# A change to a kernel

A Trainium2 kernel in raw Bass. Each change is traced through the code before it is run; then its result is given, and at the end why.

## The inputs

From the reference program:

~~~python
D_MODEL = 1024
BATCH = 1
SEQ = 512
DEPTH = 1
D_MIX = D_MODEL
D_MLSTM = D_MIX // 2
D_POOL = D_MIX - D_MLSTM
N_MLSTM_HEADS = 4
HEAD_DIM = D_MLSTM // N_MLSTM_HEADS
POOL_WINDOWS = (2, 4, 8, 16)
N_POOL_GROUPS = len(POOL_WINDOWS)
POOL_GROUP_DIM = D_POOL // N_POOL_GROUPS
N_DIRS = 2
N_GATE_COLS = N_DIRS * 2 * N_MLSTM_HEADS
D_IN_PROJ = 4 * D_MLSTM + N_GATE_COLS + D_POOL
D_FF = 4 * D_MODEL
CHUNK = 128
EPS = 1e-6
SSD_EXPAND = 2
D_INNER = SSD_EXPAND * D_MODEL
SSD_HEAD_DIM = 64
SSD_HEADS = D_INNER // SSD_HEAD_DIM
SSD_GROUPS = 4
SSD_HEADS_PER_GROUP = SSD_HEADS // SSD_GROUPS
SSD_STATE = 128
SSD_CONV = 4
SSD_CHUNK = 128
SSD_CONV_DIM = D_INNER + 2 * SSD_GROUPS * SSD_STATE
MLA_HEADS = 16
MLA_Q_LORA = 256
MLA_KV_LORA = 128
MLA_NOPE = 64
MLA_ROPE = 32
MLA_QK_DIM = MLA_NOPE + MLA_ROPE
MLA_V_DIM = 64
MLA_WIDTH = MLA_HEADS * MLA_V_DIM
ROPE_THETA = 10000.0
ATTN_Q_BLOCK = 128
D_FF_2 = 2816
FFN_CONV = 3
NORM_EPS = 1e-6
OFF_Z = D_INNER
def setup_inputs(seed=0):
    out = dict(first_inputs(seed))
    for name, value in second_inputs(seed + 1).items():
        if name != "x":
            out[name + "_2"] = value
    return out
def setup_inputs(seed=0):
    import zlib
    import numpy as np
    out = dict(_drawn_inputs(seed))
    spreads = {}
    factors = {'b_igate': 8.0,
     'g_head': 4.433,
     'norm_mix_g_2': 3.298,
     'conv_ssd_b_2': 4.123,
     'ssd_norm_g_2': 19.63,
     'q_a_norm_g_2': 8.0,
     'kv_a_norm_g_2': 8.0,
     'q_norm_g_2': 8.0,
     'k_norm_g_2': 8.0,
     'gate_b_2': 8.0,
     'norm_ffn_g_2': 11.54,
     'conv_ffn_b_2': 12.9,
     'd_skip_2': 42.096}
    for name, (base, spread) in spreads.items():
        noise = np.random.default_rng([zlib.crc32(name.encode()), seed]).standard_normal(out[name].shape)
        drawn = base * np.exp(spread * noise) if base else spread * noise
        out[name] = __import__('jax').numpy.asarray(drawn.astype(out[name].dtype))
    for name, factor in factors.items():
        out[name] = (out[name] * factor).astype(out[name].dtype)
    return out
~~~

## The kernel

This version passes the check below. Parts that the changes do not touch are left out, as marked.

~~~python
import numpy as np
import concourse.bass as bass
import concourse.mybir as mybir
P = 128
S = 512
D = 1024
KT = D // P
TOK = S // P
EPS = 1e-6
H1, DH = 4, 128
G1 = 36
WINDOWS = (2, 4, 8, 16)
SSD_H, SSD_P, SSD_G, XS_T, BC_T, TAPS = 32, 64, 4, 16, 8, 4
QH, QK, NOPE, ROPE, VD = 16, 96, 64, 32, 64
HU = 8
# ... lines 16 to 37 left out
SLAB0, SLABS, FREED, PLACE, _freed, _freed_wide = {}, {}, {}, [], 0, 2
for _name, _whole, _first, _n in PLAN:
# ... lines 40 to 42 left out
        FREED[_name], _freed_wide = _freed_wide, _freed_wide + _n
    elif _name not in OWN_BANKS:
        FREED[_name], _freed = _freed, _freed + 2 * _n
# ... lines 46 to 49 left out
for _name, _n in [("c", 8), ("b_ada", 48), ("g_mix", 8), ("gate_bias", 1), ("g_head", 4), ("pool_scale", 4),
                  ("g_ffn", 8), ("g_final", 8), ("g_mix2", 8), ("conv_w", 96), ("conv_b", 24), ("dt_bias", 1),
                  ("a_log", 1), ("d_skip", 16), ("ssd_g", 16), ("qa_g", 2), ("kva_g", 1),
# ... lines 53 to 56 left out
def build(nc, x_d, slabs_d, ada_d, cols_d, gate_w_d, pool_w_d, consts_d, inv_d, rope_d, qkg_d, out_d):
# ... lines 58 to 60 left out
    K = 1024
    def at(name, shape, dt, offset):
        return nc.alloc_sbuf_tensor_at(name, [P] + shape, dt, offset=base + offset)
# ... lines 64 to 70 left out
    Z = A + 106 * K
# ... lines 72 to 76 left out
    ident16, causal16 = mask16[:, 0, :], mask16[:, 1, :]
# ... lines 78 to 83 left out
    pick = at("pick", [32], f32r, Z + 4928)
# ... lines 85 to 95 left out
    ada_chunk = [at(f"ada_chunk_{n}", [2048], f32, place) for n, place in enumerate(ADA_AT)]
    ada_sum = [at(f"ada_sum_{n}", [2048], f32, place) for n, place in enumerate((SUM1, SUM2))]
# ... lines 98 to 129 left out
    h3_hi, h3_lo = h3[:, 0:KT, :], h3[:, KT:, :]
# ... lines 131 to 135 left out
    xdt = at("xdt", [TOK, SSD_H * SSD_P], f32, 64 * K)
    cpad = at("cpad", [2, S + 4], f32, 0)
    cacc = at("cacc", [2, S], f32, 4 * K + 256)
    sm = at("sm", [1280], f32, A + 88 * K)
    p2 = [at(f"p2_{n}", [1280], f32, off) for n, off in enumerate((A + 93 * K, A + 98 * K, 0, 5 * K))]
    drow = at("drow", [4, S], f32, A + 88 * K)
# ... lines 142 to 147 stand in the diff
    zt = at("zt", [S], f32, A + 54 * K)
    rs_g = at("rs_g", [SSD_G, S], f32, A + 97 * K)
    sq_l = at("sq_l", [3, S], f32, 8 * K + 256)
    rs_l = at("rs_l", [2, S], f32, A + 99 * K)
    ys_hi = at("ys_hi", [XS_T, S], f32r, 64 * K)
    ys_lo = at("ys_lo", [XS_T, S], f32r, A)
# ... lines 154 to 160 left out
    tt = [at(f"tt_{n}", [HU, QK], f32, place) for n, place in enumerate((A + 48 * K, A + 51 * K, 80 * K))]
    tsq = [at(f"tsq_{n}", [HU, QK], f32, place) for n, place in enumerate((12 * K, 83 * K))]
# ... lines 163 to 174 left out
    p3 = [at(f"p3_{n}", [1280], f32, place) for n, place in enumerate((80 * K, A + 48 * K))]
# ... lines 176 to 186 left out
    banks = [nc.alloc_psum_tensor(f"bank{n}", [P, S], f32) for n in range(8)]
    sems = {}
    def sem(name):
        if name not in sems:
            sems[name] = nc.alloc_semaphore(name)
        return sems[name]
    def col(name, n=0, first=0, rows=P):
        return cols[first:first + rows, bass.ds(COLS[name] + n, 1)]
# ... lines 195 to 201 left out
        def tell(self, ins, name, value):
            ins.then_inc(sem(name), 1)
            self.eng.wait_ge(sem(name), value)
    def spans(back):
        out, used = [], 0
        for j in range(TOK):
            lo, hi = (0, P * (j + 1)) if back else (P * j, S)
            out.append((j, lo, hi, used))
            used += hi - lo
        return out
    def paired(back):
        out, used = [], 0
        for j in (1, 0, 2, 3) if back else (0, 1, 3, 2):
            lo, hi = (0, P * (j + 1)) if back else (P * j, S)
            out.append((j, lo, hi, used))
            used += hi - lo
        return out
    def score_rows(back):
        return ((4, 0, 256), (3, 256, 768), (2, 768, 1280)) if back else ((2, 0, 512), (3, 512, 1024), (4, 1024, 1280))
    def diagonals(a, back):
        first, wide = (P, a[:, 2 * P:]) if back else (7 * P, a[:, 0:8 * P])
        wide = wide.rearrange("p (r c) -> p r c", r=2)
        near = a[:, first:first + 2 * P].rearrange("p (r c) -> p r c", r=2)
        far = wide[:, :, 3 * P:] if back else wide[:, :, 0:P]
        return far, near
    pool_banks, turn_banks = [banks[n] for n in (2, 3, 5, 6)], [banks[n] for n in (7, 2, 3, 5)]
    group_banks, latent_banks = [banks[n] for n in (2, 3, 4, 7)], [banks[n] for n in (5, 6)]
    def group_total(g):
        return xbc[:, XS_T + g, :]
    def group_square(pair):
        return xbc[:, XS_T + (SSD_G if pair % 4 else 0) + pair // 4, :]
    def score_place(j):
# ... lines 234 to 240 stand in the diff
    def unit_product(eng, n):
        if n % 4 == 3 and n != 11:
            eng.wait_ge(sem("tile_done"), 2 * (UQ_AT + (UKV_AT,))[min(n // 4, 2)] + 2)
        else:
            eng.wait_ge(sem("unit_done"), n + 1 - (n > 3) - (n > 7))
    def width(n):
        return UQ_COLS if n in UQ_AT else SLAB
    block = nc.Block()
    with block:
        @block.sync
        def _(sp):
# ... lines 252 to 256 left out
            for n in range(N_SLABS):
# ... lines 258 to 266 left out
                if n == SLAB0["xbc"] + 1:
                    sp.wait_ge(sem("bank_free_wide"), FREED["ff2b"] + KT)
                    sp.dma_start(spill_x, x[:]).then_inc(sem("x_spilled"), 16)
                if n >= SLOTS:
                    sp.wait_ge(sem("tile_done"), 2 * (n - SLOTS) + 2)
                if n == SLAB0["mla"] + 3:
                    sp.wait_ge(sem("p3_made"), TOK * QH)
                    sp.wait_ge(sem("x_spilled"), 16)
# ... lines 275 to 288 left out
        def _(act):
            do = Steps(act, "act_step")
            n_sq, n_root = 0, 0
            def fn(out, in_, f, **kw):
                return act.activation(out, in_, f, **kw)
            def tile_ready(name, t):
                act.wait_ge(sem("tile_done"), 2 * SLAB0[name] + t + 1)
            def free(ins, name, t):
                do.tell(ins, "bank_free", FREED[name] + t + 1)
            def weight_head(n):
# ... lines 299 to 301 left out
                do.tell(fn(w_hi[:, n % SLOTS, 0:width(n)], raw[:, n % SLOTS, 0:width(n)], ACT.Copy), "w_head", n + 1)
# ... lines 303 to 309 left out
            def root(buf, totals=None, floor=eps):
# ... lines 311 to 318 left out
                if totals is None:
                    do.tell(fn(buf[:], banks[7][:], ACT.Sqrt, bias=floor), "root_ready", n_root)
                else:
                    do.tell(fn(rs_col, banks[7][:, 0:TOK], ACT.Sqrt, bias=floor), "root_ready", n_root)
            def root_copy(n):
                act.wait_ge(sem("root_spread"), n)
                do.tell(fn(rs[:], root_bank[:], ACT.Copy), "root_copied", n - 1)
# ... lines 326 to 328 left out
            def heads(stage, shift=None, place=h_hi):
                for k in range(KT):
# ... lines 331 to 333 left out
                    if shift is None:
                        do.tell(fn(place[:, k, :], src[:], ACT.Copy), "h_head", n)
                    else:
                        do.tell(fn(place[:, k, :], src[:], ACT.Identity, bias=mod[:, shift + k:shift + k + 1]), "h_head", n)
# ... lines 338 to 408 left out
            for n in range(2 * H1):
                exponentials1(n)
                for name, t in BESIDE[n]:
                    if name == "u":
                        act.wait_ge(sem("u_zeroed"), 1)
                        tile_ready("u", t)
                        free(fn(u[:, t, PAD:PAD + S], banks[t % 2][:], ACT.Copy), "u", t)
                    elif name == "o":
                        tile_ready("o", t)
                        act.wait_ge(sem("ada_used"), 21)
                        free(fn(og[:, t, :], banks[t % 2][:], ACT.Tanh, scale=0.5), "o", t)
# ... lines 420 to 430 left out
            def pool_head(g):
                act.wait_ge(sem("pool_done"), g + 1)
                do.tell(fn(pool_hi[:, g, :], pool_banks[g][:], ACT.Copy, scale=col("pool_scale", g)), "pool_head", g + 1)
# ... lines 434 to 436 left out
            do.tell(fn(head_scale[:], head_sums[:], ACT.Sqrt, scale=1.0 / DH, bias=eps), "head_root", 1)
# ... lines 438 to 440 left out
            for head in range(H1):
                act.wait_ge(sem("head_gated"), head + 1)
                do.tell(fn(y_hi[:, head, :], (t0, t1)[head % 2][:], ACT.Copy, scale=half_gain[:, head:head + 1]), "y_head", head + 1)
# ... lines 444 to 449 left out
            for half, name in enumerate(("ff1a", "ff1b")):
                for t in range(16):
# ... lines 452 to 454 left out
                    free(fn(relu[:, t % 2, :], banks[t % 2][:], ACT.Relu), name, t)
                    if t % 2:
                        weight_head(SLAB0[name] + t // 2 + 2)
                for n in range(8):
                    weight_head(SLAB0[name.replace("1", "2")] + n + 2)
                    if name == "ff1b":
                        unscaled_head(3, n, h_hi, gain[:, n:n + 1], ("bank_free_wide", FREED["ff2b"]))
            root(rs, totals=2, floor=eps_squared)
            act.wait_ge(sem("total_used"), 3)
            do.tell(fn(rs_x_col, banks[2][:, 0:TOK], ACT.Sqrt, bias=eps), "x_root", 1)
            weight_head(SLAB0["xbc"])
            heads(3, place=h3_hi)
            root_copy(2)
            act.wait_ge(sem("bank_free"), FREED["misc"] + 2)
            for t in (2, 3):
                tile_ready("misc", t)
                free(fn(qa[:, t, :] if t < 3 else mz[:], banks[t % 2][:], ACT.Copy), "misc", t)
            weight_head(SLAB0["xbc"] + 1)
            act.wait_ge(sem("x_spilled"), 16)
            for k in range(3):
                do.tell(fn(sq_l[:, k, :], qa[:, k, :], ACT.Square), "latent_squares", k + 1)
            def latent_roots():
                act.wait_ge(sem("latent_mean"), 2)
                for n, width in enumerate((2 * P, P)):
                    do.tell(fn(rs_l[:, n, :], latent_banks[n][:], ACT.Sqrt, scale=D / width, bias=eps), "latent_root", n + 1)
            act.wait_ge(sem("dt_negabs"), 1)
            do.tell(fn(drow[0:32, 1, :], drow[0:32, 1, :], ACT.Exp), "dt_exp", 1)
            act.wait_ge(sem("dt_onep"), 1)
            do(fn(small[0:32, 1:2], col("a_log", 0, 0, 32), ACT.Exp))
            do.tell(fn(drow[0:32, 3, :], drow[0:32, 2, :], ACT.Ln), "dt_ln", 1)
            act.wait_ge(sem("cpad_zeroed"), 1)
            def conv_in(n):
# ... lines 487 to 489 left out
                do(fn(cpad[:, n % 2, TAPS - 1:TAPS - 1 + S], banks[n % 2][:], ACT.Copy))
                free(fn(cacc[:, n % 2, :], banks[n % 2][:], ACT.Identity, scale=col("conv_w", TAPS * n + TAPS - 1), bias=col("conv_b", n)),
# ... lines 492 to 498 left out
            for n in range(XS_T + BC_T):
                if n + 1 < XS_T + BC_T:
                    conv_in(n + 1)
                conv_out(n)
                if n == 5:
                    latent_roots()
                if n == 3:
# ... lines 506 to 533 stand in the diff
                    act.wait_ge(sem("square_added"), pair - pair // 4 - 1)
                do.tell(fn(group_square(pair), xbc[:, pair, :], ACT.Square), "pair_squared", pair + 1)
            for hd in range(2):
                exponentials(hd)
            for pair in range(XS_T):
                if pair + 1 < XS_T:
                    for hd in (2 * pair + 2, 2 * pair + 3):
# ... lines 541 to 547 left out
            for g in range(SSD_G):
                act.wait_ge(sem("group_mean"), g + 1)
                do.tell(fn(rs_g[:, g, :], group_banks[g][:], ACT.Sqrt, bias=eps), "group_root", g + 1)
            for t in range(16):
# ... lines 552 to 554 left out
                free(fn(mix[:, t, :] if t < 8 else gm[:, t - 8, :], banks[t % 2][:], ACT.Sigmoid, bias=col("gate_b", t)),
# ... lines 556 to 562 left out
            do.tell(fn(nope_gain[0:NOPE, :], banks[5][0:NOPE, 0:1], ACT.Copy), "gain_ready", 1)
# ... lines 564 to 566 left out
            def query_in(n):
# ... lines 568 to 571 left out
                do.tell(fn(tt[n % 2][:, :, 0:NOPE], by_head(first, NOPE), ACT.Copy), "unit_taken", n + 1)
# ... lines 573 to 580 left out
            def value_in(n):
                c, tok = n // 4 - 2, n % 4
                do.tell(fn(v2[:, tok, S * c:S * c + S], unit_banks[n % 2][1][:], ACT.Copy), "unit_taken", n + 1)
            def unit_out(n):
                queries, c, tok = n < 8, n // 4 % 2, n % 4
                act.wait_ge(sem("heads_turned"), n + 1)
                for half in range(2):
                    h0 = 8 * c + 4 * half
                    ins = fn((q2 if queries else k2)[0:QK, h0:h0 + 4, P * tok:P * tok + P],
                             turned_banks(n)[half][0:QK, :].rearrange("p (h t) -> p h t", h=4), ACT.Copy,
                             scale=nope_gain if queries else 1.0)
# ... lines 592 to 595 left out
            def unit_root(n):
                act.wait_ge(sem("unit_summed"), n + 1)
                do.tell(fn(stat[:, n % 2, 1, :], stat[:, n % 2, 0, :], ACT.Sqrt, scale=1.0 / QK, bias=eps), "unit_root", n - 7)
            for first, slab in ((0, SSD_AT[3]), (4, SSD_AT[5])):
# ... lines 600 to 609 left out
                if first:
                    act.wait_ge(sem("unit_summed"), 8)
                    do.tell(fn(q_root[:], q_sum[:], ACT.Sqrt, scale=1.0 / QK, bias=eps), "q_root", 1)
# ... lines 613 to 621 left out
            for n in range(8, 16):
# ... lines 623 to 629 left out
                if n == 14:
                    do(fn(small[:, 3:4], small[:, 0:1], ACT.Exp))
            unit_out(15)
            for step in range(QH + 1):
                if step < QH:
# ... lines 635 to 637 left out
                    for i, lo, hi, used in spans(1):
                        act.wait_ge(sem("max_made"), TOK * hd + i + 1)
                        do.tell(fn(p3[hd % 2][:, used:used + hi], banks[i][:, 0:hi], ACT.Exp,
                                   scale=q_scale[:, TOK * (hd // HU) + i, hd % HU:hd % HU + 1],
                                   bias=mx[:, hd % 2, 1, i:i + 1], accum_out=mx[:, hd % 2, 2, i:i + 1]),
# ... lines 643 to 663 left out
            act.wait_ge(sem("bank_free"), FREED["upa"] + 2)
            for name, pairs, down, rest in (("upa", range(16), "downa", 8), ("upb", range(16, UP_T), "downb", 2)):
                for pair in pairs:
                    if pair:
                        weight_head(SLAB0[name] + pair - pairs[0] + 2)
                        for m in range(2):
# ... lines 670 to 673 left out
                            free(fn(facc[:, m, :], up_banks[pair][m][:], ACT.Identity, scale=col("convf_w", TAPS_F * tile + TAPS_F - 1),
                                    bias=col("convf_b", tile)), name, t)
# ... lines 676 to 680 left out
        def _(dve):
            do = Steps(dve, "dve_step")
            n_root = 0
            def free(ins, name, t, which="bank_free"):
                do.tell(ins, which, FREED[name] + t + 1)
# ... lines 686 to 701 left out
            def add_to_x(name, gate=None, wide=False, total=0, between=None, weighted=None, unscaled=None):
                for m in range(KT):
# ... lines 704 to 708 left out
                    if gate is None:
                        ins = dve.tensor_tensor(x[:, m, :], bank[:], x[:, m, :], ALU.add)
                    else:
                        ins = dve.scalar_tensor_tensor(x[:, m, :], bank[:], mod[:, gate + m:gate + m + 1], x[:, m, :],
                                                       ALU.mult, ALU.add)
                    free(ins, name, m, "bank_free_wide" if wide else "bank_free")
                    if total:
# ... lines 716 to 720 left out
                        else:
                            do(dve.tensor_tensor(square, x[:, m, :], x[:, m, :], ALU.mult))
                            if weighted is not None:
                                ins = dve.scalar_tensor_tensor(t0[:], square, weighted[:, m:m + 1], t0[:], ALU.mult, ALU.add)
# ... lines 725 to 728 left out
                            ins = dve.tensor_tensor(acc, acc, square, ALU.add)
# ... lines 730 to 741 left out
            def add_chunk(n):
# ... lines 743 to 746 left out
                else:
                    ins = dve.scalar_tensor_tensor(acc, ada_chunk[n][:], c_act[:, n % KT:n % KT + 1], acc, ALU.mult, ALU.add)
# ... lines 749 to 759 left out
            def modulated(stage, scale, shift=None, place=(h_hi, h_lo), slab=None):
# ... lines 761 to 775 left out
                for k in range(KT):
# ... lines 777 to 780 left out
                    if shift is None:
                        ins = dve.tensor_tensor(place[1][:, k, :], src, head, ALU.subtract)
                    else:
                        ins = dve.scalar_tensor_tensor(place[1][:, k, :], src, mod[:, shift + k:shift + k + 1], head,
# ... lines 785 to 828 left out
            total, a, top = r2, li, ge
# ... lines 830 to 848 left out
            def weighted(n):
# ... lines 850 to 856 left out
                two, two_more = diagonals(place, back)
                do(dve.tensor_tensor(two, two, keep, ALU.mult))
                do.tell(dve.tensor_tensor(two_more, two_more, keep, ALU.mult), "p1_made", n + 1)
            def normalised(n):
# ... lines 861 to 864 left out
                for half in range(2):
                    sums, two = halves[half][:, :, DH:DH + 1], slice(2 * half, 2 * half + 2)
# ... lines 867 to 870 left out
                for t in range(TOK):
                    out, num, scale = hm[:, t, head, :], halves[t // 2][:, t % 2, 0:DH], den_col[:, back, t:t + 1]
                    if back:
                        ins = dve.scalar_tensor_tensor(out, num, scale, out, ALU.mult, ALU.add)
# ... lines 875 to 906 left out
            for head in range(H1):
                scale = head_scale[:, TOK * head:TOK * head + TOK].unsqueeze(2).to_broadcast([P, TOK, DH])
# ... lines 909 to 911 left out
            def head_gated(head):
# ... lines 913 to 915 left out
                do.tell(dve.scalar_tensor_tensor((t0, t1)[head % 2][:], og[:, head, :], 1.0, turn_banks[head][:], ALU.add, ALU.mult),
# ... lines 917 to 928 left out
            do(dve.memset(pick[:].bitcast(f32), 0.0))
            do(dve.tensor_copy(pick[0:32, :], ident[0:32, 0:32]))
            do(dve.tensor_copy(pick[32:64, :], ident[32:64, 32:64]))
            do(dve.tensor_copy(mask16_made[:, 0, :], ident))
            do(dve.tensor_copy(mask16_made[:, 1, :], causal))
            do.tell(dve.tensor_copy(mask16[:], mask16_made[:]), "mask_made", 1)
# ... lines 935 to 938 left out
            add_to_x("out", GT1, total=1, between=last_third)
# ... lines 940 to 943 left out
            do(dve.tensor_scalar(square_gain, square_gain, EPS, None, ALU.add))
            for half, (up, down) in enumerate((("ff1a", "ff2a"), ("ff1b", "ff2b"))):
                for t in range(16):
                    dve.wait_ge(sem("bank_free"), FREED[up] + t + 1)
# ... lines 948 to 952 left out
                add_to_x(down, GT2, wide=True, total=2 * half, weighted=square_gain if half else None,
                         unscaled=(3, h_hi, h_lo, lambda m: twice[:, m:m + 1]) if half else None)
            modulated(3, lambda k: twice[:, k:k + 1], place=(h3_hi, h3_lo), slab=SLAB0["misc"])
            def first_tiles(name, places):
                dve.wait_ge(sem("tile_done"), 2 * SLAB0[name] + 2)
                dve.wait_ge(sem("root_copied"), n_root - 2)
                for t in range(2):
                    free(dve.tensor_tensor(places[t], first_banks[t][:], rs[:], ALU.mult), name, t)
            first_tiles("misc", [qa[:, t, :] for t in range(2)])
            weight_tail(SLAB0["xbc"] + 1)
            dve.wait_ge(sem("bank_free"), FREED["misc"] + 4)
            d0, d1, d2, d3 = (drow[0:32, n, :] for n in range(4))
            do(dve.tensor_scalar(d0, mz[0:32, :], col("dt_bias", 0, 0, 32), None, ALU.add))
            do.tell(dve.scalar_tensor_tensor(d1, d0, -1.0, d0, ALU.mult, ALU.min), "dt_negabs", 1)
            dve.wait_ge(sem("dt_exp"), 1)
            do.tell(dve.tensor_scalar(d2, d1, 1.0, None, ALU.add), "dt_onep", 1)
            do(dve.scalar_tensor_tensor(d1, d2, -1.0, d1, ALU.add, ALU.subtract))
# ... lines 970 to 973 left out
            do(dve.scalar_tensor_tensor(d0, d0, 0.0, d3, ALU.max, ALU.add))
            do(dve.tensor_scalar(d1, d0, small[0:32, 1:2], -1.0, ALU.mult, ALU.mult))
            do(dve.memset(d2, 1.0))
            do(dve.tensor_tensor_scan(acum[0:32, :], d2, d1, 0.0, ALU.mult, ALU.add))
            dve.wait_ge(sem("acum_zeroed"), 1)
            do(dve.tensor_copy(acum_parts[0:32, :], acum[0:32, :]))
            do(dve.tensor_tensor(acum_parts[32:64, :], acum[0:32, :], acum_parts[0:32, :].bitcast(f32), ALU.subtract))
            do.tell(dve.tensor_scalar(d3, acum[0:32, :], -1.0, None, ALU.mult), "dt_rows", 1)
            def latent(n, first, last):
                dve.wait_ge(sem("latent_root"), n + 1)
                do(dve.reciprocal(rs_l[:, n, :], rs_l[:, n, :]))
                for k in range(first, last):
                    do(dve.scalar_tensor_tensor(qa[:, k, :], qa[:, k, :], col("qa_g", k), rs_l[:, n, :], ALU.mult, ALU.mult))
            def dt_weighted(n):
                quad, tok = n // 4, n % 4
                dve.wait_ge(sem("xs_turned"), n + 1)
                scale = dt_col[:, tok, 8 * quad:8 * quad + 8].unsqueeze(2).to_broadcast([P, 8, SSD_P])
                do.tell(dve.tensor_tensor(xdt[:, tok, S * quad:S * quad + S].rearrange("p (h e) -> p h e", h=8),
                                          banks[2 + n % 2][:].rearrange("p (h e) -> p h e", h=8), scale, ALU.mult),
                        "xdt_made", n + 1)
            for n in range(XS_T + BC_T):
                dve.wait_ge(sem("bank_free"), FREED["xbc"] + n + 1)
                acc, pad = cacc[:, n % 2, :], cpad[:, n % 2, :]
                for tap in range(TAPS - 1):
                    ins = dve.scalar_tensor_tensor(acc, pad[:, tap:tap + S], col("conv_w", TAPS * n + tap), acc,
                                                   ALU.mult, ALU.add)
# ... lines 1000 to 1007 left out
                if n == 13:
                    latent(1, 2, 3)
                if n == 5:
                    dve.wait_ge(sem("dt_col_ready"), 1)
                if n % 2 and 5 <= n < 21:
                    for unit in (n - 5, n - 4):
# ... lines 1014 to 1024 stand in the diff
                    dve.wait_ge(sem("pair_squared"), pair + 1)
                    total = group_total(pair // 4)
                    do.tell(dve.tensor_tensor(total, total, group_square(pair), ALU.add), "square_added", pair - pair // 4)
            do.tell(dve.memset(mean[:], 1.0 / (4 * P)), "mean_set", 1)
            def masked_scores(g):
                for j, lo, hi, used in sorted(paired(0), key=lambda block_row: block_row[0] != 2):
                    bank, first = score_place(j)
                    dve.wait_ge(sem("s2_done"), 2 * g + (1 if j == 2 else 2))
                    ins = dve.tensor_copy(sm[:, used:used + hi - lo], banks[bank][:, first:first + hi - lo])
# ... lines 1034 to 1037 left out
                two, two_more = diagonals(sm, 0)
                keep = keep_up.unsqueeze(1).to_broadcast([P, 2, P])
                do(dve.tensor_tensor(two, two, keep, ALU.mult))
                do(dve.tensor_tensor(two_more, two_more, keep, ALU.mult))
            def weighted_scores(hd):
                dve.wait_ge(sem("e2_made"), hd + 1)
                do.tell(dve.tensor_tensor(p2[hd % 4][:], p2[hd % 4][:], sm[:], ALU.mult), "p2_made", hd + 1)
# ... lines 1045 to 1063 left out
            for g in range(SSD_G):
                dve.wait_ge(sem("group_root"), g + 1)
                do(dve.reciprocal(rs_g[:, g, :], rs_g[:, g, :]))
                for k in range(4 * g, 4 * g + 4):
                    do(dve.scalar_tensor_tensor(zt[:], xbc[:, k, :], col("ssd_g", k), rs_g[:, g, :], ALU.mult, ALU.mult))
                    do.tell(split(ys_hi[:, k, :], ys_lo[:, k, :], zt[:]), "ys_split", k + 1)
# ... lines 1070 to 1077 left out
            def gains(keys):
                return (qk_g[:, keys, first:first + half].unsqueeze(1).to_broadcast([P, TOK, half]) for first in (NOPE, NOPE + half))
# ... lines 1080 to 1082 left out
            for keys, table in ((1, k_rope), (0, q_rope)):
# ... lines 1084 to 1088 left out
                if keys:
# ... lines 1090 to 1092 left out
                    do(dve.tensor_reduce(k_sum, squared, AX.X, ALU.add))
# ... lines 1094 to 1096 left out
                    do(dve.tensor_tensor(kr_col[:], table[:, 0, :, :], table[:, 1, :, :], ALU.add))
            def mixed_ssd(m):
                dve.wait_ge(sem("tile_done"), 2 * SSD_AT[m] + 2)
                do.tell(dve.tensor_tensor(mix[:, m, :], mix[:, m, :], banks[2 + m % 2][:], ALU.mult), "bank_free_wide",
                        FREED["ssd_a"] + m + 1)
            def unit_sums(n):
                tok = n % 4
                dve.wait_ge(sem("unit_squared"), n + 1)
                if n < 8:
                    do.tell(dve.tensor_reduce(q_sum[:, n, :], tsq[0][:], AX.X, ALU.add), "unit_summed", n + 1)
                else:
                    do(dve.tensor_reduce(stat[:, n % 2, 0, :], tsq[n % 2][:, :, 0:NOPE], AX.X, ALU.add))
                    do.tell(dve.tensor_scalar(stat[:, n % 2, 0, :], stat[:, n % 2, 0, :], k_sum[:, tok:tok + 1], None, ALU.add),
                            "unit_summed", n + 1)
            def keys_scaled(n):
                tok, scale, place = n % 4, stat[:, n % 2, 2, :], tt[(n - 8) % 3]
                dve.wait_ge(sem("unit_root"), n - 7)
                do(dve.reciprocal(scale, stat[:, n % 2, 1, :]))
                dve.wait_ge(sem("heads_turned"), 8 if n < 11 else n - 2)
                do(dve.tensor_tensor(place[:, :, 0:NOPE], unit_banks[n % 2][0][:].rearrange("p (h e) -> p h e", h=HU),
                                     scale.unsqueeze(2).to_broadcast([P, HU, NOPE]), ALU.mult))
                do.tell(dve.tensor_tensor(place[:, :, NOPE:QK], kr_col[:, tok, :].unsqueeze(1).to_broadcast([P, HU, ROPE]),
                                          scale.unsqueeze(2).to_broadcast([P, HU, ROPE]), ALU.mult), "heads_scaled", n + 1)
# ... lines 1120 to 1158 left out
            def maxima(hd):
                for i, lo, hi, used in spans(1):
                    dve.wait_ge(sem("s3_done"), TOK * hd + i + 1)
                    top, bias = (mx[:, hd % 2, n, i:i + 1] for n in range(2))
# ... lines 1163 to 1200 left out
            for up, pairs in (("upa", range(16)), ("upb", range(16, UP_T))):
                for pair in pairs:
# ... lines 1203 to 1205 left out
                    for m in range(2):
                        dve.wait_ge(sem("bank_free"), FREED[up] + 2 * place + m + 1)
# ... lines 1208 to 1212 left out
                        for tap in range(TAPS_F - 1):
                            ins = dve.scalar_tensor_tensor(acc, pad[:, tap:tap + S], col("convf_w", TAPS_F * tile + tap),
# ... lines 1215 to 1231 left out
        def _(pool):
# ... lines 1233 to 1238 left out
            for g, size in enumerate(WINDOWS):
                pool.wait_ge(sem("bank_free"), FREED["u"] + g + 1)
# ... lines 1241 to 1251 left out
            pool.wait_ge(sem("x_spilled"), 16)
            pool.wait_ge(sem("h_scaled"), 3 * KT)
            do.tell(pool.memset(cpad[:], 0.0), "cpad_zeroed", 1)
            for hd in range(QH):
                for i, lo, hi, used in spans(1):
                    if i % 2 == 0:
                        pool.wait_ge(sem("totals_inverted"), 2 * hd + i // 2 + 1)
                    part, total = p3[hd % 2][:, used:used + hi], mx[:, hd % 2, 2, i:i + 1]
                    pool.tensor_scalar(part, part, total, 1.0, ALU.mult, ALU.mult).then_inc(sem("p3_scaled"), 1)
        @block.tensor
        def _(pe):
            n_sq = 0
            def three(out, w, a, start, stop):
                pe.matmul(out, w[0], a[0], start=start, stop=False)
                pe.matmul(out, w[0], a[1], start=False, stop=False)
                return pe.matmul(out, w[1], a[0], start=False, stop=stop)
            def weights(slab, tile, n=1):
                part = slice(P * tile, P * (tile + n))
                return w_hi[:, slab % SLOTS, part], w_lo[:, slab % SLOTS, part]
            def product(name, hi, lo, kt=KT, slabs=None, stage=None, between=None, made=None):
                wide = name in WIDE
                bank0, which = (2, "bank_free_wide") if wide else (0, "bank_free")
                for n in range(SLABS[name]) if slabs is None else slabs:
# ... lines 1275 to 1277 left out
                    pe.wait_ge(sem("w_split"), slab + 1)
                    if n == 0 and stage is not None:
                        if FREED[name]:
                            pe.wait_ge(sem("bank_free"), FREED[name])
# ... lines 1282 to 1289 left out
                    for m in range(1 if wide else 2):
                        t = n if wide else 2 * n + m
                        if FREED[name] + t > 1:
                            pe.wait_ge(sem(which), FREED[name] + t - 1)
# ... lines 1294 to 1317 left out
            def product_from_unscaled(name, u, h, stage, totals):
                slab = SLAB0[name]
                pe.wait_ge(sem("w_split"), slab + 1)
# ... lines 1321 to 1329 left out
                pe.wait_ge(sem("w_split"), slab + 2)
                pe.wait_ge(sem("bank_free"), FREED[name])
# ... lines 1332 to 1357 left out
            def tile(name, t):
                slab, m = SLAB0[name] + t // 2, t % 2
                pe.wait_ge(sem("w_split"), slab + 1)
                pe.wait_ge(sem("bank_free"), FREED[name] + t - 1)
# ... lines 1362 to 1364 left out
            def value_tile(name, m):
                slab = SLAB0[name]
                pe.wait_ge(sem("w_split"), slab + 1)
                pe.wait_ge(sem("bank_free"), FREED[name] + m - 1)
# ... lines 1369 to 1384 left out
            pe.wait_ge(sem("w_split"), 1)
# ... lines 1386 to 1435 left out
            pe.wait_ge(sem("bank_free"), FREED["v_0"] + 2)
            broadcast(0)
            pass_scores(0)
            for n in range(2 * H1):
# ... lines 1440 to 1447 left out
                if n + 1 < 2 * H1:
                    if n + 1 == 4:
                        pe.wait_ge(sem("bank_free"), FREED["k_1"] + 2)
# ... lines 1451 to 1469 left out
            for n in range(4):
                slab = SLAB0["out"] + n
                pe.wait_ge(sem("w_split"), slab + 1)
# ... lines 1473 to 1476 left out
                if n == 0:
                    pe.wait_ge(sem("bank_free"), FREED["out"])
                    for k in (4, 5, 6, 7, 0, 1, 2, 3):
                        (hi, lo), at_k = mixed(k)
                        pe.wait_ge(sem("pool_split" if k >= 4 else "y_split"), at_k + 1)
                        for m in range(2):
                            last = three(banks[m][:], weights(slab, KT * m + k), (hi[:, at_k, :], lo[:, at_k, :]), k == 4, k == 3)
# ... lines 1484 to 1490 left out
                for m in range(2):
                    pe.wait_ge(sem("bank_free"), FREED["out"] + 2 * n + m - 1)
                    for k in range(KT):
                        (hi, lo), at_k = mixed(k)
                        last = three(banks[m][:], weights(slab, KT * m + k), (hi[:, at_k, :], lo[:, at_k, :]), k == 0, k == KT - 1)
# ... lines 1496 to 1506 left out
            product_from_unscaled("misc", (h_hi, h_lo), (h3_hi, h3_lo), 3, two_totals)
            def latent_means():
                pe.wait_ge(sem("latent_squares"), 3)
                for n, tiles in enumerate(((0, 1), (2,))):
# ... lines 1511 to 1521 left out
            for slab in range(SLABS["xbc"]):
                product("xbc", h3_hi, h3_lo, slabs=(slab,), between=latent_means)
# ... lines 1524 to 1528 left out
                        pe.transpose(banks[4][:, P + 32 * t:P + 32 * t + 32], drow[0:32, 0, tok], ident[0:32, 0:32])
                        last = pe.transpose(banks[7][:, P * t:P * t + P], mz[:, tok], ident)
                    last.then_inc(sem("dt_turned"), 1)
                if 2 <= slab < 10:
                    for unit in (2 * slab - 4, 2 * slab - 3):
                        turn_inputs(unit)
# ... lines 1535 to 1546 stand in the diff
                    if g == 0 and j == 0:
                        pe.wait_ge(sem("bank_free"), FREED["xbc"] + XS_T + BC_T)
                    if g and j == 2:
                        pe.wait_ge(sem("ys_made"), 4 * g - 1)
                    elif g and j == 0:
                        pe.wait_ge(sem("s2_taken"), 2 * g)
                    bank, first = score_place(j)
                    last = pe.matmul(banks[bank][:, first:first + hi - lo], xbc[:, XS_T + g, P * j:P * j + P],
                                     xbc[:, XS_T + SSD_G + g, lo:hi], start=True, stop=True)
                    if j >= 2:
                        last.then_inc(sem("s2_done"), 1)
# ... lines 1558 to 1587 stand in the diff
                    group_scores(pair // 4 + 1)
                pair_values(pair)
                if pair + 2 < XS_T:
                    for hd in (2 * pair + 4, 2 * pair + 5):
                        running_sums(hd)
            pe.wait_ge(sem("mean_set"), 1)
# ... lines 1594 to 1600 left out
            pe.wait_ge(sem("bank_free"), FREED["gates"])
            product("gates", h3_hi, h3_lo, between=last_means)
# ... lines 1603 to 1606 left out
            def unit(n):
# ... lines 1608 to 1610 left out
                pe.wait_ge(sem("w_split"), slab + 1)
                pe.wait_ge(sem("qn_made"), 3 if queries else 1)
                if n == 0:
                    pe.wait_ge(sem("bank_free"), FREED["gates"] + 16)
# ... lines 1615 to 1624 left out
                for half, (lo, hi) in enumerate(((0, NOPE), (NOPE, wide))):
                    for k in range(kt):
                        kk = k if queries else 2
                        last = three(unit_banks[n % 2][half][:, 0:HU * (hi - lo)], (qn_hi[:, kk, tok], qn_lo[:, kk, tok]),
# ... lines 1629 to 1633 left out
            def turn_heads(n):
# ... lines 1635 to 1637 left out
                if n == 9:
                    pe.wait_ge(sem("bank_free_wide"), FREED["ssd_a"] + 8)
# ... lines 1640 to 1645 left out
            for t in range(8):
                pe.wait_ge(sem("w_split"), SSD_AT[t] + 1)
                pe.wait_ge(sem("bank_free_wide"), FREED["ssd_a"] + t - 1)
                if t == 1:
                    gain_turn()
                for k in range(16):
                    if t == 0:
                        pe.wait_ge(sem("ys_split"), k + 1)
                    last = three(banks[2 + t % 2][:], weights(SSD_AT[t], k), (ys_hi[:, k, :], ys_lo[:, k, :]), k == 0, k == 15)
# ... lines 1655 to 1669 left out
            def scores(hd):
                for i, lo, hi, used in spans(1):
# ... lines 1672 to 1674 left out
                    pe.matmul(banks[i][:, P * i:hi], ident16, causal16, start=False, stop=True)\
                      .then_inc(sem("s3_done"), 1)
            def turn_probabilities(hd):
                if hd:
                    pe.wait_ge(sem("pt_made"), hd)
                for i, lo, hi, used in spans(1):
                    pe.wait_ge(sem("p3_scaled"), TOK * hd + i + 1)
                    for j in range(i + 1):
                        bank, first = ((4, 0), (5, 0), (6, 0), (5, 384))[j]
                        last = pe.transpose(banks[bank][:, first + P * (i - j):first + P * (i - j) + P],
                                            p3[hd % 2][:, used + P * j:used + P * j + P], ident)
# ... lines 1686 to 1696 left out
            pe.wait_ge(sem("mask_made"), 1)
# ... lines 1698 to 1713 left out
            for t in range(4, 2 * SLABS["upa"]):
                slab, m = SLAB0["upa"] + t // 2, t % 2
                pe.wait_ge(sem("w_split"), slab + 1)
                if t >= 6:
                    pe.wait_ge(sem("bank_free"), FREED["upa"] + t - 5)
# ... lines 1719 to 1782 left out
               "d_skip": tiles(np.repeat(one["d_skip_2"], SSD_P)), "ssd_g": tiles(one["ssd_norm_g_2"]),
# ... lines 1784 to 1788 left out
    at = np.arange(P)
# ... lines 1790 to 1808 left out
~~~

## The check

Each version is built for the chip and then run in the instruction-level simulator with its race detector on. The run must end, and the outputs must be finite and agree with the reference within bounds. A version can fail by a data race, a semaphore race, a deadlock, NaN or inf, wrong values, a read of memory that it has not written, or a refusal by the build. The simulator fills memory that was never written with NaN and refuses most reads of bytes that still belong to an earlier tile. The race detector takes semaphore waits and drains, with what follows from them, as order. Queue order serves between TensorE's matmuls and transposes, except in the row-tile case below; on another engine it does not order a compute instruction's write after an earlier compute instruction's read, whatever the distance. It also counts as data races, when nothing orders them, two engines on one PSUM bank and 32-partition quadrant, reads included; two matmuls from different row tiles of one tiling mode into one bank and quadrant; and two Pool instructions in which different Q7 cores both read or both write the same 16 partitions, the cores being counted from each operand's start partition. A wait on an engine's compute instruction covers its earlier compute instructions. Most reads of SBUF or PSUM bytes last written under another tensor's name are refused, padding included.

## Change 1, to the kernel above

~~~diff
--- before.py
+++ after.py
@@ -142,6 +142,7 @@
     acum = at("acum", [S], f32, A + 97 * K)
     acum_parts = at("acum_parts", [S], f32r, A + 103 * K)
     nac_col = at("nac_col", [TOK, SSD_H], f32, A + 105 * K)
+    acum_col = at("acum_col", [TOK, SSD_H], f32, 15 * K)
     dt_col = at("dt_col", [TOK, SSD_H], f32, A + 105 * K + 512)
     rope = at("rope", [2, TOK, ROPE // 2], f32, A + 105 * K)
     qk_g = at("qk_g", [2, QK], f32, A + 104 * K)
@@ -234,7 +235,7 @@
         return ((1, 0), (2, 0), (6, 0), (2, 384))[j]
     first_banks, root_bank = [banks[n] for n in (4, 5)], banks[6]
     up_banks = [(first_banks, banks[0:2], banks[6:8])[n % 3] for n in range(SLABS["upa"])] + [banks[0:2]] * SLABS["upb"]
-    near_banks, far_banks = [banks[n] for n in (5, 7)], [banks[n] for n in (3, 4)]
+    sum_banks, z_banks, value_banks = [banks[n] for n in (3, 4)], [banks[n] for n in (0, 5)], [banks[n] for n in (6, 7)]
     unit_banks = [(banks[0], banks[1]), (banks[4], banks[5])]
     def turned_banks(n):
         return banks[6:8] if n < 8 or n % 2 == 0 else banks[2:4]
@@ -506,28 +507,33 @@
                     act.wait_ge(sem("dt_turned"), 1)
                     for first, place in ((0, nac_col), (P, dt_col)):
                         do(fn(place[:], banks[4][:, first:first + P].rearrange("p (t g) -> p t g", t=TOK), ACT.Copy))
+                    act.wait_ge(sem("x_spilled"), 16)
+                    do(fn(acum_col[:], banks[4][:, 0:P].rearrange("p (t g) -> p t g", t=TOK), ACT.Copy, scale=-1.0))
                     do.tell(fn(kr_col[:], banks[7][:].rearrange("p (t g) -> p t g", t=TOK)[:, :, 64:64 + ROPE], ACT.Copy),
                             "dt_col_ready", 1)
             def half_tanh(pair):
                 act.wait_ge(sem("tile_done"), 2 * SLAB0["z"] + pair + 1)
                 if pair:
                     act.wait_ge(sem("z_used"), pair)
-                do.tell(fn(zt[:], banks[0][:], ACT.Tanh, scale=0.5), "z_tanh", pair + 1)
+                do.tell(fn(zt[:], z_banks[pair % 2][:], ACT.Tanh, scale=0.5), "z_tanh", pair + 1)
             def exponentials(hd):
                 act.wait_ge(sem("bc2_done"), hd + 1)
-                e2, shift = p2[hd % 4], nac_col[:, :, hd:hd + 1]
+                e2, total = p2[hd % 4], sum_banks[hd % 2]
                 if hd == 2:
                     act.wait_ge(sem("x_spilled"), 16)
-                for nth, (j, lo, hi, used) in enumerate(paired(0)):
-                    if hd >= 4:
-                        act.wait_ge(sem("pv2_done"), TOK * (hd // 2 - 2) + nth + 1)
-                    do(fn(e2[:, used:used + P], near_banks[hd % 2][:, lo:lo + P], ACT.Exp, bias=shift[:, j, :]))
+                if hd >= 4:
+                    act.wait_ge(sem("pv2_done"), TOK * (hd // 2 - 1))
+                for j, lo, hi, used in paired(0):
+                    do(fn(e2[:, used:used + P], total[:, lo:lo + P], ACT.Relu, scale=-1.0, bias=acum_col[:, j, hd:hd + 1]))
                     if j < TOK - 1:
-                        ins = fn(e2[:, used + P:used + hi - lo], far_banks[hd % 2][:, lo + P:hi], ACT.Exp, bias=shift[:, j, :])
-                        if nth < TOK - 1:
+                        ins = fn(e2[:, used + P:used + hi - lo], total[:, lo + P:hi], ACT.Exp, bias=nac_col[:, j, hd:hd + 1])
+                        if j < TOK - 2:
                             do(ins)
                         else:
-                            do.tell(ins, "e2_made", hd + 1)
+                            do.tell(ins, "row_used", hd + 1)
+                two, two_more = diagonals(e2, 0)
+                do(fn(two, two, ACT.Exp, scale=-1.0))
+                do.tell(fn(two_more, two_more, ACT.Exp, scale=-1.0), "e2_made", hd + 1)
             def pair_square(pair):
                 act.wait_ge(sem("z_used"), pair + 1)
                 if pair % 4 >= 2:
@@ -1014,11 +1020,11 @@
                         dt_weighted(unit)
             def gate(pair):
                 dve.wait_ge(sem("z_tanh"), pair + 1)
-                free(dve.scalar_tensor_tensor(zt[:], zt[:], 1.0, banks[0][:], ALU.add, ALU.mult), "z", pair)
+                free(dve.scalar_tensor_tensor(zt[:], zt[:], 1.0, z_banks[pair % 2][:], ALU.add, ALU.mult), "z", pair)
             def gated_pair(pair):
                 y = xbc[:, pair, :]
                 dve.wait_ge(sem("pv2_done"), TOK * (pair + 1))
-                do.tell(dve.scalar_tensor_tensor(y, y, col("d_skip", pair), banks[6][:], ALU.mult, ALU.add), "ys_made", pair + 1)
+                do.tell(dve.scalar_tensor_tensor(y, y, col("d_skip", pair), value_banks[pair % 2][:], ALU.mult, ALU.add), "ys_made", pair + 1)
                 do.tell(dve.scalar_tensor_tensor(y, zt[:], 0.5, y, ALU.mult, ALU.mult), "z_used", pair + 1)
             def add_square(pair):
                 if pair % 4:
@@ -1535,12 +1541,9 @@
             pe.wait_ge(sem("xdt_made"), TOK * 4)
             def running_sums(hd):
                 if hd >= 2:
-                    pe.wait_ge(sem("e2_made"), hd - 1)
-                picked, near = pick[:, hd:hd + 1].to_broadcast([P, P]), near_banks[hd % 2]
-                pe.matmul(far_banks[hd % 2][:, P:S], picked, acum_parts[:, P:S], start=True, stop=True)
-                pe.matmul(near[:], picked, acum_parts[:], start=True, stop=False)
-                pe.matmul(near[:].rearrange("p (j t) -> p j t", j=TOK), causal16, ident16.unsqueeze(1).to_broadcast([P, TOK, P]),
-                          start=False, stop=True).then_inc(sem("bc2_done"), 1)
+                    pe.wait_ge(sem("row_used"), hd - 1)
+                pe.matmul(sum_banks[hd % 2][:], pick[:, hd:hd + 1].to_broadcast([P, P]), acum_parts[:], start=True, stop=True)\
+                  .then_inc(sem("bc2_done"), 1)
             def group_scores(g):
                 pe.wait_ge(sem("xbc_ready"), XS_T + SSD_G + g + 1)
                 for j, lo, hi, used in sorted(spans(0), key=lambda block_row: block_row[0] != 2):
@@ -1558,30 +1561,29 @@
             def z_tile(pair):
                 slab, m = SLAB0["z"] + pair // 2, pair % 2
                 pe.wait_ge(sem("w_split"), slab + 1)
-                if pair:
-                    pe.wait_ge(sem("bank_free"), FREED["z"] + pair)
+                if pair != 1:
+                    pe.wait_ge(sem("bank_free"), FREED["z"] + pair - 1)
                 for k in range(KT):
-                    last = three(banks[0][:], weights(slab, KT * m + k), (h3_hi[:, k, :], h3_lo[:, k, :]), k == 0, k == KT - 1)
+                    last = three(z_banks[pair % 2][:], weights(slab, KT * m + k), (h3_hi[:, k, :], h3_lo[:, k, :]), k == 0, k == KT - 1)
                 last.then_inc(sem("tile_done"), 1)
             def pair_values(pair):
                 pe.wait_ge(sem("p2_made"), 2 * pair + 2)
-                if pair:
-                    pe.wait_ge(sem("ys_made"), pair)
+                if pair >= 2:
+                    pe.wait_ge(sem("ys_made"), pair - 1)
                 pe.wait_ge(sem("s2_taken"), 2 * min((pair + 1) // 4, SSD_G - 1) + 1)
                 for nth, (j, lo, hi, used) in enumerate(paired(0)):
                     for half in range(2):
                         hd = 2 * pair + half
-                        last = pe.matmul(banks[6][64 * half:64 * half + 64, lo:hi],
+                        last = pe.matmul(value_banks[pair % 2][64 * half:64 * half + 64, lo:hi],
                                          xdt[:, j, SSD_P * hd:SSD_P * hd + SSD_P], p2[hd % 4][:, used:used + hi - lo],
                                          start=nth == 0, stop=nth == TOK - 1)
                     last.then_inc(sem("pv2_done"), 1)
-            group_scores(0)
-            pe.wait_ge(sem("mask_made"), 1)
             for hd in range(2):
                 running_sums(hd)
             for pair in range(XS_T):
                 z_tile(pair)
                 if pair == 0:
+                    group_scores(0)
                     for hd in (2, 3):
                         running_sums(hd)
                 if pair % 4 == 3 and pair + 1 < XS_T:
~~~

### Trace

1. Hunks in order.
   - Alloc: new `acum_col` [4,32] f32, 512 bytes at 15K.
   - Banks: `near_banks` (5,7) and `far_banks` (3,4) become `sum_banks` (3,4), `z_banks` (0,5), `value_banks` (6,7).
   - ACT: one more copy out of bank 4, scaled by -1. `half_tanh` reads `z_banks`. `exponentials` is rewritten with Relu and then Exp, and gains semaphore `row_used`.
   - DVE: `gate` and `gated_pair` read alternating banks.
   - PE: `running_sums` is one matmul waiting `row_used`.
   - PE: `z_tile` waits `bank_free` at FREED+pair-1. `pair_values` waits `ys_made` at pair-1.
   - PE: the early `mask_made` wait goes, and `group_scores(0)` moves behind `z_tile(0)`.

2. Is 15K free for `acum_col`? It covers 15360 to 15872. `sq_l` ends at 8K+256+6K = 14K+256, `p2[3]` at 10K, `cacc` at 8K+256, and `tsq[0]` (12K, 3072 bytes) at 15K exactly.
   - The range lies in `x`, if `x` starts at 0 as the `x_spilled` waits suggest. ACT waits `x_spilled` 16 just before the write. ACT also passed `cpad_zeroed`, which Pool gave after `h_scaled` 3*KT, so x's readers are finished.
   - The reload of x sits behind `p3_made` TOK*QH, long after the last head. Some other placements are left out, and no printed one collides.

3. Who writes `acum_col` before its first read? ACT itself, at n == 3, with `do`, which waits. The source is bank 4 columns 0:128, the same bytes as `nac_col` (-acum), so scale -1 gives acum. The copy precedes `dt_col_ready`. PE next writes bank 4 in `running_sums(1)`, after `xdt_made` 16, and DVE waited `dt_col_ready` before that work. The bias `acum_col[:, j, hd:hd+1]` is [P,1], a legal pointer operand.

4. Arithmetic. Partition s of block j, column t of the bank holds acum[t].
   - Off-diagonal: exp(acum[t] - acum[s]), as before.
   - Diagonal: Relu(-acum[t] + acum[s]), then exp(-that). acum falls with t, since `d1` is minus a positive dt times a positive exp. So t >= s gives the right factor and t < s gives exp(0) = 1. Does that 1 leak? `masked_scores` multiplies the diagonal blocks of `sm` by `keep_up`, and `weighted_scores` multiplies by `sm`, so it becomes 0. The old mask matmul was needed only against overflow, and Relu now serves that.

5. Does `diagonals(e2, 0)` hit the right blocks? `paired(0)` gives j=0 used 0 (width 512), j=1 used 512 (384), j=3 used 896 (128), j=2 used 1024 (256). The diagonal blocks start at 0, 4P, 7P and 8P. `wide` = 0:8P in two rows of 4P, first P of each: 0 and 4P. `near` = 7P:9P: 7P and 8P. All four are exponentiated once and no off-diagonal block twice. Each in-place Exp follows Relus that were waited for.

6. `row_used`: the loop order is 0,1,3,2. `j < TOK - 2` sends j=0 and 1 to `do`. j=3 has only its Relu, and j=2 comes last and tells. So one increment per head falls after all seven reads of the sum bank, the Relu of j=3 among them. `running_sums(hd)` waits hd-1: head 2 waits 1 (head 0 read, bank 3), head 17 waits 16 (head 15, bank 4), head 31 waits 30 (head 29). Only ACT increments it.

7. p2 reuse: head 4 waits `pv2_done` 4*(2-1) = 4, pair 0 whole. Head 31 waits 4*14 = 56, pairs 0 to 13, and `p2[3]` last held head 27 of pair 13. The old finest wait reached the same value at nth 3. PE has issued those values before sums 2p+2, so no cycle appears from this.

8. z banks. Pair 0 waits FREED["z"]-1. With xbc's 24 tiles just before z, that is the release of tile 22, last in bank 0. Pair 1 has no wait and writes bank 5. Who last read bank 5? `latent_roots` at ACT n=5. PE's `xdt_made` 16 needs DVE n=19, behind `bank_free` increments by later ACT instructions, so it is ordered. Pair 2 waits FREED+1 (gate 0), pair 3 FREED+2 (gate 1), pair 15 FREED+14 (gate 13). `zt` stays single and `half_tanh` still waits `z_used`. `gates` waits FREED["gates"], covering gate 15.

9. Value banks. Pair 2 in bank 6 waits `ys_made` 1, so pair 0 was read. Pair 15 in bank 7 waits 14, so pair 13 was read. Pair 1's first write of bank 7 meets the older `kr_col` read, closed by `dt_col_ready` through `xdt_made`.
   - Scores j=2 also use bank 6. `group_scores(g)` is issued at pair 4g-1 and waits `ys_made` 4g-1, which covers pair 4g-2, the last in bank 6. Pair 4g-1 writes bank 7. Pair 4g writes bank 6 after `s2_taken` 2g+1, the copy out of j=2. For pair 0 it waits 1. The even/odd split falls exactly right.

10. Bank × quadrant collisions: banks 3 and 4 have only PE and ACT, under `bc2_done` and `row_used`. Banks 0 and 5 go PE, ACT, DVE under `tile_done`, `z_tanh`, `bank_free`. Banks 1 and 2 are unchanged. The later `group_banks` (2,3,4,7): heads 30 and 31 were read before `p2_made` 32, and bank 7's group 3 mean needs squares of pair 15, behind `ys_made` 16. The waits in `last_means` are left out.

11. The move of `group_scores(0)`: `running_sums(0)` now runs behind `xdt_made` 16 alone, without `xbc_ready` 21 and `bank_free`. Could `exponentials(0)` or `(1)` overwrite something live? `p2[1]` at A+98K to A+103K covers part of `acum` and `rs_l`. DVE's `latent(1, 2, 3)` is at n=13, units 14 and 15 of `xdt_made` come at n=19, and a wait on an engine's compute instruction covers its earlier compute instructions. Heads 2 and 3 cover `cpad` and `cacc`; ACT runs every `conv_out` first, though its waits are in left-out lines.

12. Removed `mask_made`: it ordered `ident16`/`causal16`, which `running_sums` no longer reads. `pick` is written earlier on DVE, and `xdt_made` covers it. PE still waits `mask_made` before the attention part.

13. Can `z_tile(0)` before `group_scores(0)` deadlock? It needs `w_split` SLAB0["z"]+1. If DVE split that slab only after `masked_scores(0)`, DVE would wait `s2_done` and PE the split. The splits in the xbc loop are left out. Slab xbc+1 is already split before that loop, so splitting runs ahead of use and z's first slab would be ready by the end. No printed line shows a cycle. Its `bank_free` value comes from ACT's conv, which does not wait on scores.

14. `bank_free` increments change engine from ACT to DVE at z. Gate 0 needs `z_tanh` 1, which ACT issues after conv 23's told release, so the counts stay ordered.

15. Weighing: no printed line leads to a fault. The riskiest access is PE's write of bank 6 shared by scores and even pairs, closed by `ys_made` 4g-1 and `s2_taken` 2g+1. Second is the moved `group_scores(0)`, resting on unseen split order. The forecast is a pass.

Verdict before the run: it passes the check (chance of passing: 84 in 100).

### Result

The version passed the check. It also gave the right result on a Trainium2 chip.

## Why change 1 passed

A near version failed with a data race:

~~~text
PsumBankConflict: PSUM bank conflict (core 0): PE WRITE(bank0) and the earlier Activation READ(bank0) both use PSUM bank 0, partitions 0-31, and nothing orders them: the earlier instruction is Activation instruction #315 and engine PE is only synchronized with Activation instructions through #312.
Prior Instruction I-1462 : ACT Activation wait:S[act_step]>=53 out=[dt.float32@cacc_135_set:[[1024, 128], [1, 512]]] in=[dt.float32@bank0_set:[[512, 128], [1, 512]], dt.float32@cols_54_set+215:[[454, 128], [1, 1]], dt.float32@cols_54_set+188:[[454, 128], [1, 1]], 0] func=ActivationFunctionType.Identity  update:S[bank_free]++1
[cut]
~~~

From that version to this one:

~~~diff
--- before.py
+++ after.py
@@ -1562,5 +1562,5 @@
                 slab, m = SLAB0["z"] + pair // 2, pair % 2
                 pe.wait_ge(sem("w_split"), slab + 1)
-                if pair >= 2:
+                if pair != 1:
                     pe.wait_ge(sem("bank_free"), FREED["z"] + pair - 1)
                 for k in range(KT):
~~~

The easiest place to break is the first write of bank 0 by `z_tile(0)`. Before the change, `group_scores(0)` ran ahead of it, and its wait on `FREED["xbc"] + XS_T + BC_T` (the releases of all 24 conv tiles) protected bank 0. The change moves `group_scores(0)` behind `z_tile(0)`, so that wait comes too late.

The line that replaces it is `if pair != 1:` with `FREED["z"] + pair - 1`. For pair 0 this is `FREED["z"]` minus 1, the release of conv tile 22, the last tile in bank 0.

The near version had `if pair >= 2:`, so pair 0 had no `bank_free` wait. Its message names a PE write of bank 0 against an Activation Identity read of bank 0 into `cacc` that updates `bank_free`. Counting the printed column names puts `conv_w` at 97 and `conv_b` at 193. Columns 188 and 215 are therefore 97+4·22+3 and 193+22, which is tile 22.

Pair 1 needs no wait. It writes bank 5, whose last reader, `latent_roots`, precedes `xdt_made` 16.

The deciding rule comes from the message and the PSUM skill page: two engines on one bank and quadrant need an order, and PE's own queue gives none against Activation.

The trace in hindsight. Step 8 decided it: it found that pair 0 waits for "the release of tile 22, last in bank 0". Step 11 saw that `running_sums(0)` lost the `bank_free` wait. Neither step says that `z_tile(0)` lost it too, and step 15 ranks bank 6 as riskier than bank 0.

Step 10 is false in "banks 3 and 4 have only PE and ACT": `dt_weighted` on DVE reads bank 3 for odd units just before, closed by `xdt_made` 16.

Step 7 is false in "PE has issued those values before sums 2p+2": the sums of heads 2 and 3 are issued before `pair_values(0)`, and `pair_values(p)` precedes the sums of heads 2p+4 and 2p+5. Those are the heads whose `pv2_done` wait asks for pair p, so the conclusion that no cycle appears stands.

The other recounted values hold: waits of 30 and 56 for head 31, FREED+14 for pair 15, and diagonal blocks at 0, 4P, 7P and 8P.

Steps 10, 11 and 13 rested in part on left-out lines (`last_means`, the `conv_out` waits, the split order). The pass settles these for the simulator, and the chip gave the right result.

To carry over. When a block that holds a bank's release wait is moved behind another writer of that bank, check that the new first writer waits for the last reader of that same bank, including at loop trip 0.
